# A change to a kernel

A Trainium2 kernel in Tile. Each change is traced through the code before it is run; then its result is given, and at the end why.

## The inputs

From the reference program:

~~~python
D_MODEL = 1024
BATCH = 1
SEQ = 256
DEPTH = 1
D_MIX = 2 * D_MODEL
D_SSD = D_MIX // 2
D_SC = D_MIX - D_SSD
SSD_HEADDIM = 64
SSD_HEADS = D_SSD // SSD_HEADDIM
SSD_GROUPS = 4
SSD_HPG = SSD_HEADS // SSD_GROUPS
SSD_STATE = 128
SSD_CONV = 4
D_XBC = D_SSD + 2 * SSD_GROUPS * SSD_STATE
CHUNK = 128
SC_GROUPS = 16
SC_CONV = 3
N_META = 16
META_PAD = CHUNK - N_META
IN_COLS = D_SSD + D_XBC + SSD_HEADS + 3 * D_SC
N_EXPERT_GROUPS = 4
EXPERTS_PER_GROUP = 4
N_EXPERTS = N_EXPERT_GROUPS * EXPERTS_PER_GROUP
TOP_K = 2
D_EXPERT = 512
EPS = 1e-6
kernel_name = "hymba_ssd_shortconv_hier_moe_block"
_drawn_inputs = setup_inputs
def setup_inputs(seed: int = 0) -> dict:
    key = jax.random.key(seed)
    ks = jax.random.split(key, 24)
    f32 = jnp.float32
    nrm = lambda k, shp, s: (jax.random.normal(k, shp, f32) * s)
    dt0 = jnp.exp(jax.random.uniform(ks[6], (DEPTH, SSD_HEADS), f32, np.log(1e-3), np.log(1e-1)))
    return {
        "x": jax.random.normal(ks[0], (BATCH, SEQ, D_MODEL), f32),
        "meta_tokens": nrm(ks[1], (N_META, D_MODEL), 1.0),
        "norm_mix": 1.0 + nrm(ks[2], (DEPTH, D_MODEL), 0.02),
        "w_in": nrm(ks[3], (DEPTH, D_MODEL, IN_COLS), D_MODEL ** -0.5),
        "ssd_conv_w": nrm(ks[4], (DEPTH, SSD_CONV, D_XBC), SSD_CONV ** -0.5),
        "ssd_conv_b": nrm(ks[5], (DEPTH, D_XBC), 0.02),
        "dt_bias": dt0 + jnp.log(-jnp.expm1(-dt0)),
        "A_log": jnp.log(jax.random.uniform(ks[7], (DEPTH, SSD_HEADS), f32, 1.0, 16.0)),
        "D_skip": 1.0 + nrm(ks[8], (DEPTH, SSD_HEADS), 0.1),
        "ssd_norm": 1.0 + nrm(ks[9], (DEPTH, D_SSD), 0.02),
        "sc_conv_w": nrm(ks[10], (DEPTH, SC_CONV, D_SC), SC_CONV ** -0.5),
        "sc_norm": 1.0 + nrm(ks[11], (DEPTH, D_SC), 0.02),
        "w_out": nrm(ks[12], (DEPTH, D_MIX, D_MODEL), D_MIX ** -0.5),
        "norm_ffn": 1.0 + nrm(ks[13], (DEPTH, D_MODEL), 0.02),
        "router_group_w": nrm(ks[14], (DEPTH, D_MODEL, N_EXPERT_GROUPS), D_MODEL ** -0.5),
        "router_group_b": nrm(ks[15], (DEPTH, N_EXPERT_GROUPS), 0.01),
        "router_expert_w": nrm(ks[16], (DEPTH, D_MODEL, N_EXPERTS), D_MODEL ** -0.5),
        "router_expert_b": nrm(ks[17], (DEPTH, N_EXPERTS), 0.01),
        "expert_w_gate": nrm(ks[18], (DEPTH, N_EXPERTS, D_MODEL, D_EXPERT), D_MODEL ** -0.5),
        "expert_w_up": nrm(ks[19], (DEPTH, N_EXPERTS, D_MODEL, D_EXPERT), D_MODEL ** -0.5),
        "expert_w_down": nrm(ks[20], (DEPTH, N_EXPERTS, D_EXPERT, D_MODEL), D_EXPERT ** -0.5),
        "norm_final": 1.0 + nrm(ks[21], (D_MODEL,), 0.02),
    }
def setup_inputs(seed=0):
    import zlib
    import numpy as np
    out = dict(_drawn_inputs(seed))
    spreads = {}
    factors = {'ssd_conv_b': 2.734,
     'ssd_norm': 2.791,
     'sc_norm': 4.348,
     'norm_ffn': 3.066,
     'router_group_b': 64.0,
     'router_expert_b': 6.744,
     'norm_final': 7.586}
    for name, (base, spread) in spreads.items():
        noise = np.random.default_rng([zlib.crc32(name.encode()), seed]).standard_normal(out[name].shape)
        drawn = base * np.exp(spread * noise) if base else spread * noise
        out[name] = __import__('jax').numpy.asarray(drawn.astype(out[name].dtype))
    for name, factor in factors.items():
        out[name] = (out[name] * factor).astype(out[name].dtype)
    return out
~~~

## The kernel

This version passes the check below. Parts that the changes do not touch are left out, as marked.

~~~python
import concourse.bass as bass
import concourse.tile as tile
from concourse import mybir
from concourse._compat import with_exitstack
from contextlib import ExitStack, nullcontext
F32 = mybir.dt.float32
F32R = mybir.dt.float32r
BF = mybir.dt.bfloat16
I32 = mybir.dt.int32
AF = mybir.ActivationFunctionType
OP = mybir.AluOpType
AX = mybir.AxisListType
PSUM = bass.MemoryType.PSUM
DRAM = bass.MemoryType.DRAM
L, NM, S, D = 272, 16, 256, 1024
KT = 8
# ... lines 17 to 22 stand in the diff
    return bass.AP(tensor=ap.tensor, offset=ap.offset + offset, ap=dims)
@with_exitstack
def body(ctx, tc, x, meta_tokens, norm_mix, w_in, ssd_conv_w, ssd_conv_b, dt_bias, A_log, D_skip,
         ssd_norm, sc_conv_w, sc_norm, w_out, norm_ffn, router_group_w, router_group_b,
         router_expert_w, router_expert_b, expert_w_gate, expert_w_up, expert_w_down,
         norm_final, out, dbg=None):
    nc = tc.nc
    V, A, G, T = nc.vector, nc.scalar, nc.gpsimd, nc.tensor
    ctx.enter_context(tc.manual_schedule())
    cp = ctx.enter_context(tc.tile_pool(name="consts", bufs=1))
    ps = ctx.enter_context(tc.tile_pool(name="psum", bufs=2, space=PSUM))
    dr = ctx.enter_context(tc.tile_pool(name="dram", bufs=1, space=DRAM))
    ring = ctx.enter_context(tc.tile_pool(name="ring", bufs=RING))
    def dump(name, ap):
        if dbg is not None and name in dbg:
            nc.sync.dma_start(dbg[name], ap)
    def slot(name, pool=None):
        return (pool or ring).tile([128, 2048], F32, name=name, tag="S")
    def bank(tag, name):
        return ps.tile([128, 512], F32, name=name, tag=tag, bufs=2)
    acc = [[ps.tile([128, 512], F32, name="acc%d%d" % (b, n), bufs=1) for n in range(2)] for b in range(2)]
    CH = [("B", 2048), ("C", 2560), ("xs0", 1024), ("xs1", 1536), ("z0", 0), ("z1", 512),
          ("c0", 4112), ("h0", 5136), ("b0", 3088), ("c1", 4624), ("h1", 5648), ("b1", 3600)]
    NIN = 2 * len(CH)
# ... lines 47 to 52 stand in the diff
            if pool is None:
                nload[1] += 1
            home[j] = pool
            w = slot("w%d" % j, pool)
            if j < NIN:
                w = w.rearrange("p (k c) -> p k c", k=KT)
                q = 2 if j == 0 else 1
                for i in range(q):
# ... lines 61 to 66 stand in the diff
            else:
                pair, r = divmod(j - NW, 12)
                kind, q = divmod(r, 4)
                src = (expert_w_gate, expert_w_up, expert_w_down)[kind]
                w = w.rearrange("p (s c) -> p s c", s=2)
                for c in range(0, 1024, 512 if j == NW + 95 else 1024):
                    n = 512 if j == NW + 95 else 1024
                    nc.sync.dma_start(w[:, :, c:c + n], raw(src, 2 * pair * D * 512 + 1024 * q + c,
                                                            [[4096, 128], [D * 512, 2], [1, n]]))
            stream[j] = w
    idt = cp.tile([128, 128], F32, name="idt")
    eps = cp.tile([128, 1], F32, name="eps")
    sl = cp.tile([128, CAP], F32, name="sl")
# ... lines 80 to 86 stand in the diff
    selg = cp.tile([128, 2, 4], F32, name="selg")
    eu = ExitStack()
    up = eu.enter_context(tc.tile_pool(name="upool", bufs=1, side="right"))
    es = ExitStack()
    bp = es.enter_context(tc.tile_pool(name="bconsts", bufs=1))
    wk = es.enter_context(tc.tile_pool(name="bwork", bufs=2))
    def small(name, cols=L):
        return wk.tile([128, L], F32, name=name, tag="s", bufs=3)[:, :cols]
# ... lines 95 to 157 stand in the diff
    sup = bp.tile([128, 128], BF, name="sup")
# ... lines 159 to 199 stand in the diff
        units += [(name, 2 * j + c // 2, c, t0) for c in range(4)]
    NU = len(units)
    units += [("o", NIN + k // 2, k, 0) for k in range(16)]
    at = {(u[0], u[2]): i for i, u in enumerate(units)}
    parts = {}
    def split_hi(i):
        if i >= len(units) or i in parts:
            return
        name, j, c, _ = units[i]
# ... lines 209 to 220 stand in the diff
            A.activation(parts[i][3], yt(c), AF.Copy)
    def split_lo(i):
        if i >= len(units):
# ... lines 224 to 229 stand in the diff
            V.tensor_tensor(yl, yt(c), yh.bitcast(F32), op=OP.subtract)
    def project(i):
        name, j, c, t0 = units[i]
# ... lines 233 to 239 stand in the diff
        return p
    def out_product(i, b, ns=(0, 1)):
        wh, wl, yh, yl = parts[i][1:]
        for st_, mv in ((yh, wh), (yl, wh), (yh, wl)):
            for n in ns:
                T.matmul(acc[b][n], st_[:, 128 * b:128 * (b + 1)], mv[:, 512 * n:512 * (n + 1)],
                         start=False, stop=False, skip_group_check=True)
    araw = sA[:16, 0:L]
    tm = sA[:, 288:528]
    at_, ab, ee, s2, zz = (tm[:, 48 * i:48 * i + 48] for i in range(5))
    kk = bp.tile([128, 64], F32, name="kk")
    def dt_turn():
        tp = bank("m", "tp")
        for b in range(2):
            T.transpose(tp[:, 16 * b:16 * b + 16], araw[:, 128 * b:128 * (b + 1)], idt[:16, :16])
        T.transpose(tp[:16, 32:48], araw[:, 256:272], idt[:16, :16])
# ... lines 256 to 258 left out
        V.scalar_tensor_tensor(ab, at_, -1.0, at_, op0=OP.mult, op1=OP.max)
        A.activation(ee, ab, AF.Exp, scale=-1.0)
    def dt_softplus(n):
        hp = ab
        if n == 0:
            V.tensor_scalar(s2, ee, 2.0, None, op0=OP.add)
            V.reciprocal(s2, s2)
            V.tensor_mul(s2, s2, ee)
            V.tensor_mul(zz, s2, s2)
            V.tensor_scalar(hp, zz, 1.0 / 17, None, op0=OP.mult)
        else:
            for c in ((15, 13, 11, 9), (7, 5, 3))[n - 1]:
                V.scalar_tensor_tensor(hp, hp, 1.0 / c, zz, op0=OP.add, op1=OP.mult)
    def dt_last():
        hp, dtt, dA = ab, v["dtt"], v["dA"]
        V.scalar_tensor_tensor(hp, hp, 1.0, s2, op0=OP.add, op1=OP.mult)
        V.tensor_scalar(at_, at_, 0.0, None, op0=OP.max)
        V.scalar_tensor_tensor(dtt.rearrange("p b h -> p (b h)"), hp, 2.0, at_, op0=OP.mult, op1=OP.add)
        V.scalar_tensor_tensor(dA, dtt, -1.0, ea[:, None, :].to_broadcast([128, 3, 16]), op0=OP.mult, op1=OP.mult)
    def dt_sums():
        dtt, dA = v["dtt"], v["dA"]
        kp = bank("m", "kp")
# ... lines 281 to 283 left out
        T.matmul(kp[:16, 48:64], nones, dA[:, 1], start=True, stop=False)
# ... lines 285 to 287 left out
        T.matmul(kp[:16, 496:512], dA[:, 1], ones, start=True, stop=False)
        T.matmul(kp[:16, 496:512], dA[:16, 2], upper[:16, :16], start=False, stop=True)
        aT = wk.tile([128, 512], F32, name="r", tag="r")[:16, :S]
# ... lines 291 to 293 left out
        adr = dr.tile([16, S], F32, name="adr")
        nc.sync.dma_start(adr, aT)
        for a in range(2):
            v["abc", a] = slot("abc%d" % a).rearrange("p (h q) -> p h q", h=8)
            nc.sync.dma_start(v["abc", a], raw(adr, 8 * S * a, [[0, 128], [S, 8], [1, S]]))
        dump("dtt", dtt)
        dump("aT", aT)
    dcol = bp.tile([128, 8], F32, name="dcol")
    col = bp.tile([128, 128], F32, name="col")
    sel = bp.tile([128, 2, 128], F32R, name="sel")
    wr = bp.tile([128, KT, 32], F32, name="wr")
    four = bp.tile([128, 32], F32, name="four")
# ... lines 306 to 316 left out
        V.tensor_scalar(mask, mask, 0.0, None, op0=OP.is_ge)
# ... lines 318 to 367 left out
        V.tensor_scalar(seg2, seg2, 0.0, None, op0=OP.min)
# ... lines 369 to 421 left out
        A.activation(r, q, AF.Sqrt, bias=eps)
# ... lines 423 to 425 left out
        V.tensor_tensor(rl, r, rh.bitcast(F32), op=OP.subtract)
        rr[key] = (rh, rl)
    def scaled(key, t, n, kind, i, gcol):
        q = bank("m", "nb")[:, :S]
        rows = slice(32 * i, 32 * i + 32)
# ... lines 431 to 436 left out
    def first(i, p):
        name, j, c, t0 = units[i]
        if name == "dt":
            V.tensor_scalar(araw, p[:16], dtb, None, op0=OP.add)
        elif name[0] in "BCx":
# ... lines 442 to 461 left out
    def second(i):
        name, j, c, t0 = units[i]
# ... lines 464 to 466 left out
        elif name[0] == "h":
# ... lines 468 to 470 left out
            for sh in (1, 2):
                V.scalar_tensor_tensor(y, cc[:, c, 2 - sh:258 - sh], scw[:, 2 - sh, t:t + 1], y, op0=OP.mult, op1=OP.add)
        elif name[0] == "b":
            squares(8 + 4 * int(name[1]) + c, 1)
    pre = {}
    def before(name, c, f, *a):
        pre.setdefault(at[name, c] if isinstance(name, str) else name, []).append((f, a))
# ... lines 478 to 507 left out
    before("c1", 2, sums, 0, 8, 1, 1)
# ... lines 509 to 514 left out
    HELD = [(0, 0), (0, C + 4), (0, X0 + 3), (0, C + 6), (C, Z + 13, "CX"), (C + 3, Z + 13, "CB"), (C + 3, Z + 4),
            (C + 3, Z + 10), (X0, Z + 7, ("xs", 0), 4, L), (X0 + 4, Z + 13, ("xs", 1), 4, L),
            (X0 + 3, Z + 13, "xdt", 2, D), (Z, Z + 15, "zs", 8, S), (Z + 4, at["o", 7], ("y", 0), 8, S),
            (at["h0", 0], at["o", 15], ("y", 1), 8, S), (NU - 2, END, "yp", 8, S), (Z + 1, Z + 13, ("seg", 0), 4, 400),
            (Z + 1, Z + 13, ("seg", 1), 4, 400), (Z + 16, Z + 18, ("ysq", 0), 8, S),
            (at["b0", 0], at["o", 2], ("ysq", 1), 8, S), (at["c0", 0], at["b0", 0], "cc0", 4, 258),
            (at["c1", 0], at["b1", 0], "cc1", 4, 258), (END, END)] + 3 * [(0, END)] + [(0, at["h1", 0]), (0, 0)]
    def hold(i):
        for first_, _, *a in HELD:
            if first_ == i and a:
                w = slot("h%d" % len(v))
# ... lines 526 to 530 left out
            v["cbm"] = v["CB"][:, 0:1664].rearrange("p (g q) -> p g q", g=4)
            v["seg2"] = v["CB"][:16, 1664:1920].rearrange("p (h q) -> p h q", h=16)
            v["dtt"], v["dA"] = (v["CB"][:, 1920 + 48 * a:1968 + 48 * a].rearrange("p (b h) -> p b h", b=3)
                                 for a in range(2))
    def fill(i):
# ... lines 536 to 559 stand in the diff
        hold(i)
        if name[0] == "c" and c == 0:
            cc = v["cc" + name[1]]
        split_hi(i + 2)
        if i == B + 1:
            split_hi(i + 3)
        for f, a in pre.get(i, []):
            f(*a)
        if name == "o":
# ... lines 569 to 575 stand in the diff
            p = project(i)
            split_lo(i + 2)
            if i == B + 1:
                first(i, p)
# ... lines 580 to 584 left out
        if i == NU - 1 and dbg is not None and "yn" in dbg:
            nc.sync.dma_start(dbg["yn"][:, 0:2048], v["y", 0].rearrange("p t l -> p (t l)"))
        if i == NU - 1:
            eu.close()
            right = ctx.enter_context(tc.tile_pool(name="ring2", bufs=RING2, side="right"))
            load(RING2, right)
    if dbg is not None and "yn" in dbg:
        nc.sync.dma_start(dbg["yn"][:, 2048:4096], v["y", 1].rearrange("p t l -> p (t l)"))
    hh = slot("hh").rearrange("p (b d) -> p b d", b=2)
    hT = {}
    lp, part = {}, {}
    rp = bank("m", "rp")
# ... lines 597 to 616 stand in the diff
        if q == 0:
            lp[b] = bank("pj", "lp")
        for i in range(4):
            T.matmul(lp[b][32 * i:32 * i + 32, 0:128], wr[:, 4 * q + i], hT[b, q][:, 128 * i:128 * i + 128],
                     start=(q == 0), stop=(q == 1), tile_position=(0, 32 * i))
    def logits_part(b):
        part[b] = small("part", 128)
        V.tensor_copy(part[b], lp[b][:, 0:128])
    def logits_sum(b):
        T.matmul(rp[:, 32 * b:32 * b + 32], part[b], four, start=True, stop=True)
        V.scalar_tensor_tensor(lg[:, b], rp[:, 32 * b:32 * b + 20], rs[:, b:b + 1], rbias, op0=OP.mult, op1=OP.add)
    def places(b):
        l5 = lg[:, b].rearrange("p (s i) -> p s i", i=4)
        gt = small("gt", 80).rearrange("p (s i j) -> p s i j", i=4, j=4)
        V.tensor_tensor(gt, l5[:, :, None, :].to_broadcast([128, 5, 4, 4]),
                        l5[:, :, :, None].to_broadcast([128, 5, 4, 4]), op=OP.subtract)
        V.tensor_tensor(gt, gt, lowm[:, None].to_broadcast([128, 5, 4, 4]), op=OP.is_ge)
        V.tensor_reduce(cnt[:, b], gt, axis=AX.X, op=OP.add)
        V.scalar_tensor_tensor(mem[:, b].rearrange("p (g i) -> p g i", g=4), cnt[:, b, 1:5], 1.5,
                               cnt[:, b, 0][:, :, None].to_broadcast([128, 4, 4]), op0=OP.is_lt, op1=OP.is_gt)
    def ranks(b):
        p = rp[:, 64 + 16 * b:80 + 16 * b]
        T.matmul(p, sup, mem[:, b], start=True, stop=(b == 0))
        if b:
            T.matmul(p, onesb, mem[:, 0], start=False, stop=True)
        V.scalar_tensor_tensor(rk[:, b], mem[:, b], -1024.0, p, op0=OP.mult, op1=OP.add)
    def pick(P, pair, b):
        V.tensor_tensor(P[:, b], sl[:, None].to_broadcast([128, 2, CAP]),
                        rk[:, b, 2 * pair:2 * pair + 2][:, :, None].to_broadcast([128, 2, CAP]), op=OP.is_equal)
    def gather(P, q, tag="m", b_=(0, 1), p=None):
        if p is None:
            p = bank(tag, "xp").rearrange("p (k t) -> p k t", k=4)
        for b in b_:
            for i in range(4):
                T.matmul(p[:, i], hh[:, b].rearrange("p (m k) -> p k m", k=KT)[:, 4 * q + i],
                         P[:, b].rearrange("p s c -> p (s c)"), start=(b == 0 and i == 0), stop=(b == 1), skip_group_check=True)
        return p
    def busy(n):
        for i in range(n):
            T.matmul(wp[:, 0:128], idt, idt, start=True, stop=True)
    for i in last:
# ... lines 658 to 698 stand in the diff
        T.matmul(rp[0:1, 96:112], onesb[:, 0:1], mem[:, b], start=(b == 0), stop=(b == 1))
    most = cp.tile([1, 1], F32, name="most")
    mosti = cp.tile([1, 1], I32, name="mosti")
    V.tensor_reduce(most, rp[0:1, 96:112], axis=AX.X, op=OP.max)
    V.tensor_copy(mosti, most)
    for q in range(2):
        gather(P, q, None, (1,), xp[q])
    es.close()
    wk = ctx.enter_context(tc.tile_pool(name="dwork", bufs=1, reuse_waits="tile"))
    free = []
    dump("hh", hh)
    def refill(n):
# ... lines 711 to 719 stand in the diff
        V.tensor_reduce(mx, l10, axis=AX.X, op=OP.max)
        V.tensor_tensor(ex, l10, mx[:, :, None].to_broadcast([128, 10, 4]), op=OP.subtract)
        A.activation(ex, ex, AF.Exp)
        V.tensor_scalar(top, cnt, 1.5, None, op0=OP.is_lt)
        V.memset(top[:, :, 0], 1.0)
        V.tensor_tensor(ex, ex, top.rearrange("p b s i -> p (b s) i"), op=OP.mult)
        V.tensor_reduce(den.rearrange("p b s -> p (b s)"), ex, axis=AX.X, op=OP.add)
        V.reciprocal(den, den)
        V.tensor_tensor(ex, ex, den.rearrange("p b s -> p (b s)")[:, :, None].to_broadcast([128, 10, 4]),
                        op=OP.mult)
        V.tensor_scalar(selg, cnt[:, :, 0], 0.5, None, op0=OP.is_lt)
        for b in range(2):
            V.tensor_tensor(selg[:, b], selg[:, b], den[:, b, 0:1].to_broadcast([128, 4]), op=OP.mult)
            V.tensor_tensor(comb[:, b].rearrange("p (g i) -> p g i", g=4), ex[:, 5 * b + 1:5 * b + 5],
                            selg[:, b][:, :, None].to_broadcast([128, 4, 4]), op=OP.mult)
        for i in range(3):
            V.tensor_copy(cparts[:, :, :, i], comb)
            if i < 2:
                V.tensor_tensor(comb, comb, cparts[:, :, :, i], op=OP.subtract)
    cparts = wk.tile([128, 2, NE, 3], BF, name="cparts")
    idb = idt.bitcast(BF).rearrange("p (c h) -> p c h", h=2)[:, :, 1]
    def back(P, cm):
        p = bank("m", "ptp")
        for b in range(2):
            T.matmul(p[:, 128 * b:128 * (b + 1)], P[:, b].rearrange("p s c -> p (s c)"), idb, start=True, stop=True)
        for s in range(2):
            for b in range(2):
                T.matmul(p[64 * s:64 * s + 64, 256:259], P[:, b, s], cm[:, b, s], start=(b == 0), stop=(b == 1),
                         tile_position=(0, 64 * s))
        PT = wk.tile([128, S], F32R, name="PT", tag="PT")
        ws = wk.tile([128, 1], F32, name="ws", tag="ws")
        A.activation(PT, p[:, 0:256], AF.Copy)
        V.tensor_reduce(ws, p[:, 256:259], axis=AX.X, op=OP.add)
        return PT, ws
    def half_product(o, X, w, k, c, first_, last_):
        for s in range(2):
            T.matmul(o[64 * s:64 * s + 64], X[:, 128 * k + 64 * s:128 * k + 64 * s + 64], w[:, s, c],
                     start=first_, stop=last_, tile_position=(0, 64 * s))
    def turned(hb, hd=None):
        hbk = hb.rearrange("p (m k) -> p k m", k=4)
        p = bank("m", "hbp")
        for k in range(4):
            T.transpose(p[:, 128 * k:128 * (k + 1)], hbk[:, k], idt)
        if hd is None:
            hd = wk.tile([128, 512], F32, name="hd", tag="Yl")
        V.tensor_copy(hd, p)
        return hd
    def weighed(y, ws, Y=None):
        Yh, Yl = Y or [wk.tile([128, 512], F32R, name=n, tag=n) for n in ("Yh", "Yl")]
        A.activation(Yh, y, AF.Copy, scale=ws)
        V.scalar_tensor_tensor(Yl, y, ws, Yh.bitcast(F32), op0=OP.mult, op1=OP.subtract)
        return Yh, Yl
    def scatter(b, n, PT, Y, stop=False):
        for part in Y:
            T.matmul(acc[b][n], PT[:, 128 * b:128 * (b + 1)], part, start=False,
                     stop=stop and part is Y[-1], skip_group_check=True)
    def fin_part(q):
        p = bank("pj", "fp")
        for i in range(4):
            T.matmul(p[:, 128 * i:128 * i + 128], on1, dg[:, 4 * q + i], start=True, stop=True)
        V.tensor_copy(fin.rearrange("p (m k) -> p k m", k=KT)[:, 4 * q:4 * q + 4],
                      p.rearrange("p (k m) -> p k m", k=4))
    def w_of(pair, kind, q):
        return stream[NW + 12 * pair + 4 * kind + q]
# ... lines 784 to 798 stand in the diff
    for b in range(2):
        A.activation(hparts[0][b], hh[:, b], AF.Copy)
        if b == 0:
            A.activation(ws0, eps, AF.Silu)
        V.tensor_tensor(hh[:, b], hh[:, b], hparts[0][b], op=OP.subtract)
        A.activation(hparts[1][b], hh[:, b], AF.Copy)
        V.tensor_tensor(rem[b], hh[:, b], hparts[1][b], op=OP.subtract)
    for b in range(2):
        A.activation(hparts[2][b], rem[b], AF.Copy)
    def gather3(P, X, q):
        p = bank("pj", "xp").rearrange("p (k t) -> p k t", k=4)
        for i in range(4):
            for j in range(3):
                for b in range(2):
                    T.matmul(p[:, i], hparts[j][b].rearrange("p (m k) -> p k m", k=KT)[:, 4 * q + i],
                             P[:, b].rearrange("p s c -> p (s c)"), start=(j == b == 0), stop=(j == 2 and b == 1))
        rows(X, p, q)
    dump("comb", comb)
    done = [NW]
    def used(n):
        for i in range(n):
            free.append(home[done[0]])
            done[0] += 1
        refill(n)
    def over():
        with tc.For_i(0, NE // 2, 1) as iv:
            w = []
            for kind, src in enumerate((expert_w_gate, expert_w_up, expert_w_down)):
                for q in range(4):
                    wt = slot("over%d%d" % (kind, q), free[len(w)]).rearrange("p (s c) -> p s c", s=2)
                    for e in range(2):
                        a = src[0, bass.ds(iv * 2 + e, 1)].rearrange("e a b -> (e a b)").rearrange("(p m) -> p m", p=128)
                        nc.sync.dma_start(wt[:, e], a[:, 1024 * q:1024 * q + 1024])
                    w.append(wt)
            wo = slot("overh", free[12])
            yo = slot("overy", free[13])
            Yo = [yo[:, 512 * i:512 * i + 512].bitcast(F32R) for i in range(2)]
            hbo, Po = wo[:, 0:512], wo[:, 512:640].bitcast(BF).rearrange("p (b s c) -> p b s c", b=2, s=2)
            rkd = wo[:, 648:652].rearrange("p (b s) -> p b s", b=2)
            V.tensor_copy(rkd, rk[:, :, bass.ds(iv * 2, 2)])
            cmd = wo[:, 640:646].bitcast(BF).rearrange("p (b s i) -> p b s i", b=2, s=2)
            V.tensor_copy(cmd, cparts[:, :, bass.ds(iv * 2, 2)])
            for r in range(1, S // CAP):
                V.tensor_scalar(rkd, rkd, float(CAP), None, op0=OP.subtract)
                V.tensor_tensor(Po, sl[:, None, None].to_broadcast([128, 2, 2, CAP]),
                                rkd[:, :, :, None].to_broadcast([128, 2, 2, CAP]), op=OP.is_equal)
                Xo = wk.tile([128, KT, 128], F32, name="X")
# ... lines 846 to 848 left out
                for kind in range(2):
                    g = bank("pj", "gu")
                    for k in range(KT):
                        half_product(g, Xo.rearrange("p k t -> p (k t)"), w[4 * kind + k // 2], k,
                                     slice(k % 2 * 512, k % 2 * 512 + 512), k == 0, k == KT - 1)
                    if kind == 0:
                        A.activation(hbo, g, AF.Silu)
# ... lines 856 to 858 left out
                for n in range(2):
                    y = bank("m", "yd")
# ... lines 861 to 869 left out
    for pair in range(8):
        last = pair == 7
# ... lines 872 to 893 left out
                    Pn = wk.tile([128, 2, 2, CAP], BF, name="P", bufs=2)
# ... lines 895 to 902 left out
        PT, ws = back(P, cparts[:, :, 2 * pair:2 * pair + 2])
        if not last:
            X = wk.tile([128, KT, 128], F32, name="X")
# ... lines 906 to 909 left out
        if not last:
            gather3(Pn, X, 1)
            P = Pn
# ... lines 913 to 923 left out
        def rest(PT=PT, ws=ws, y=ys[1], Y=Y):
# ... lines 925 to 930 left out
    w = wk.tile([128, KT, 128], F32R, name="X").rearrange("p k t -> p (k t)")
# ... lines 932 to 984 left out
~~~

## The check

Each version is built for the chip and then run in the instruction-level simulator with its race detector on. The run must end, and the outputs must be finite and agree with the reference within bounds. A version can fail by a data race, a semaphore race, a deadlock, NaN or inf, wrong values, a read of memory that it has not written, or a refusal by the build. The simulator fills memory that was never written with NaN and refuses most reads of bytes that still belong to an earlier tile. Tile gives a tile its slot at its first write; tiles of one tag take their slots in the order in which the code first writes them, while other ready work may be reordered; a deadlock over slots is found when the kernel is built.

## Change 1, to the kernel above

~~~diff
--- before.py
+++ after.py
@@ -17,6 +17,7 @@
 NE, CAP = 16, 64
 EPS = 1e-6
 RING, RING2 = 21, 3
+DUM = 5
 def on_pool(name, c):
     return name not in ("o", "dt") and c % 2 == (name != "c1")
 def raw(ap, offset, dims):
@@ -47,6 +48,7 @@
     NW = NIN + 8
     stream, home = {}, {}
     nload = [0, 0]
+    between = []
     def load(n, pool=None):
         for j in range(nload[0], min(nload[0] + n, NW + 96)):
             nload[0] += 1
@@ -61,6 +63,9 @@
                     nc.sync.dma_start(w[:, :, i * (256 // q):(i + 1) * (256 // q)],
                                       raw(w_in, CH[j // 2][1] + 256 * (j % 2) + i * (256 // q),
                                           [[6160, 128], [128 * 6160, KT], [1, 256 // q]]))
+                    for a in between[:3]:
+                        nc.sync.dma_start(*a)
+                    del between[:3]
             elif j < NW:
                 w = w.rearrange("p (k c) -> p k c", k=2)
                 nc.sync.dma_start(w, raw(w_out, (j - NIN) * 256 * D, [[D, 128], [128 * D, 2], [1, D]]))
@@ -80,7 +85,6 @@
     gf = cp.tile([128, KT], F32, name="gf")
     rk = cp.tile([128, 2, NE], F32, name="rk")
     comb = cp.tile([128, 2, NE], F32, name="comb")
-    G.iota(sl, pattern=[[1, CAP]], base=-1024, channel_multiplier=0, allow_small_or_imprecise_dtypes=True)
     fcol = cp.tile([128, KT], F32, name="fcol")
     lg = cp.tile([128, 2, 20], F32, name="lg")
     cnt = cp.tile([128, 2, 5, 4], F32, name="cnt")
@@ -95,63 +99,67 @@
     v = {}
     xt = slot("xt").rearrange("p (b d) -> p b d", b=2)
     sA = slot("sA")
-    gmix, mt = sA[:, 0:1024], sA[:NM, 1024:2048]
+    gmix = sA[:, 0:1024]
+    mt, gmt, mu, blocks = (sA[:, 1024 + 128 * i:1152 + 128 * i] for i in range(4))
+    ends = sA[:, 1536:1552]
     st = slot("sB")
     pr, jp, half, half2 = (st[:, 128 * i:128 * i + 128] for i in range(4))
     selr = st[:, 512:768].rearrange("p (a c) -> p a c", a=2)
     wdt = st[:, 768:896].rearrange("p (k c) -> p k c", k=KT)
-    wdp = st[:, 1024:2048].rearrange("p (k c) -> p k c", k=KT)
     sC = slot("sC")
     Bt = sC[:, 0:1088].rearrange("p (g t) -> p g t", g=4)
     mask = sC[:, 1088:1488]
     upper, nupper, below = (sC[:, 1488 + 128 * i:1616 + 128 * i] for i in range(3))
+    zero = sC[:, 1968:1969]
     wer = st[:, 896:1024].rearrange("p (k c) -> p k c", k=KT)
     wgr = sC[:, 1872:1904].rearrange("p (k c) -> p k c", k=KT)
-    nc.sync.dma_start(mt, meta_tokens)
-    nc.sync.dma_start(xt[:, 0, :], raw(x, 0, [[D, 128], [1, D]]))
-    nc.sync.dma_start(gmix, raw(norm_mix, 0, [[0, 128], [1, D]]))
-    nc.sync.dma_start(xt[:, 1, :], raw(x, 128 * D, [[D, 128], [1, D]]))
+    nc.sync.dma_start(mt, raw(meta_tokens, 0, [[128, 128], [1, 128]]))
+    for b in range(2):
+        for n in range(2):
+            nc.sync.dma_start(xt[:, b, 512 * n:512 * n + 512], raw(x, 128 * D * b + 512 * n, [[D, 128], [1, 512]]))
+        if b == 0:
+            nc.sync.dma_start(gmt, raw(norm_mix, 0, [[0, 16], [128, 8], [1, 128]]))
+            nc.sync.dma_start(gmix, raw(norm_mix, 0, [[0, 128], [1, D]]))
     nc.sync.dma_start(wdt, raw(w_in, 3072, [[6160, 128], [128 * 6160, KT], [1, 16]]))
-    load(1)
     dtb = bp.tile([16, 1], F32, name="dtb")
-    nc.sync.dma_start(dtb, raw(dt_bias, 0, [[1, 16], [1, 1]]))
+    dsk = bp.tile([2, 8], F32, name="dsk")
+    rbias = bp.tile([128, 20], F32, name="rbias")
+    alog, ea, ones, nones = (sC[:, 1904 + 16 * i:1920 + 16 * i] for i in range(4))
+    norms = bp.tile([128, 8], F32, name="norms")
     row = lambda p, n: raw(p, 0, [[128, n], [1, 128]])
-    for p, a, n in ((ssd_conv_b, 0, 16), (ssd_conv_w, 16, 64), (sc_conv_w, 80, 24), (ssd_norm, 104, 8),
-                    (sc_norm, 112, 8), (norm_ffn, 120, 8)):
-        nc.sync.dma_start(pr[a:a + n, :], row(p, n))
-    alog, ea, ones, nones = (sC[:, 1904 + 16 * i:1920 + 16 * i] for i in range(4))
-    norms = bp.tile([128, 6], F32, name="norms")
-    nc.sync.dma_start(alog, raw(A_log, 0, [[0, 128], [1, 16]]))
-    load(5)
-    dsk = bp.tile([2, 8], F32, name="dsk")
-    nc.sync.dma_start(dsk, raw(D_skip, 0, [[1, 2], [2, 8]]))
-    nc.sync.dma_start(gf, raw(norm_ffn, 0, [[KT, 128], [1, KT]]))
-    nc.sync.dma_start(fcol, raw(norm_final, 0, [[KT, 128], [1, KT]]))
-    nc.sync.dma_start(wgr, raw(router_group_w, 0, [[4, 128], [512, KT], [1, 4]]))
-    nc.sync.dma_start(wer, raw(router_expert_w, 0, [[16, 128], [2048, KT], [1, 16]]))
-    rbias = bp.tile([128, 20], F32, name="rbias")
-    nc.sync.dma_start(rbias[:, 0:4], raw(router_group_b, 0, [[0, 128], [1, 4]]))
-    nc.sync.dma_start(rbias[:, 4:20], raw(router_expert_b, 0, [[0, 128], [1, 16]]))
+    between += [(pr[a:a + n, :], row(p, n)) for p, a, n in (
+        (ssd_conv_b, 0, 16), (ssd_conv_w, 16, 64), (sc_conv_w, 80, 24), (ssd_norm, 104, 8), (sc_norm, 112, 8),
+        (norm_ffn, 120, 8))]
+    between += [(dtb, raw(dt_bias, 0, [[1, 16], [1, 1]])), (alog, raw(A_log, 0, [[0, 128], [1, 16]])),
+                (dsk, raw(D_skip, 0, [[1, 2], [2, 8]])), (gf, raw(norm_ffn, 0, [[KT, 128], [1, KT]])),
+                (fcol, raw(norm_final, 0, [[KT, 128], [1, KT]])),
+                (wgr, raw(router_group_w, 0, [[4, 128], [512, KT], [1, 4]])),
+                (wer, raw(router_expert_w, 0, [[16, 128], [2048, KT], [1, 16]])),
+                (rbias[:, 0:4], raw(router_group_b, 0, [[0, 128], [1, 4]])),
+                (rbias[:, 4:20], raw(router_expert_b, 0, [[0, 128], [1, 16]]))]
+    load(6)
+    G.iota(jp, pattern=[[1, 128]], base=0, channel_multiplier=-1, allow_small_or_imprecise_dtypes=True)
     V.memset(eps, EPS)
+    V.tensor_scalar(idt, jp, 0.0, None, op0=OP.is_equal)
     warm = bp.tile([128, 1], F32, name="warm")
     A.activation(warm, eps, AF.Sqrt)
-    G.iota(jp, pattern=[[1, 128]], base=0, channel_multiplier=-1, allow_small_or_imprecise_dtypes=True)
     G.iota(half[:2], pattern=[[1, 128]], base=64, channel_multiplier=-64, allow_small_or_imprecise_dtypes=True)
     G.iota(mask[:, 0:256], pattern=[[1, 256]], base=16, channel_multiplier=-1, allow_small_or_imprecise_dtypes=True)
     G.iota(mask[:, 256:400], pattern=[[1, 144]], base=0, channel_multiplier=-1, allow_small_or_imprecise_dtypes=True)
     lowm = bp.tile([128, 4, 4], F32, name="lowm")
     G.iota(lowm, pattern=[[1, 4], [-1, 4]], base=0, channel_multiplier=0, allow_small_or_imprecise_dtypes=True)
-    G.memset(wdp, 0.0)
+    V.memset(zero, 0.0)
     onesb = bp.tile([128, 128], BF, name="onesb")
     V.memset(onesb, 1.0)
     V.memset(ones, 1.0)
     V.memset(nones, -1.0)
+    f0 = slot("f0").bitcast(F32R)
+    G.iota(sl, pattern=[[1, CAP]], base=-1024, channel_multiplier=0, allow_small_or_imprecise_dtypes=True)
     mean = bp.tile([128, 2, 32], F32, name="mean")
     V.memset(mean[:, 0], 1.0 / 256)
     V.memset(mean[:, 1], 0.0)
     V.memset(mean[0:64, 1, 0:16], 1.0 / 64)
     V.memset(mean[64:128, 1, 16:32], 1.0 / 64)
-    V.tensor_scalar(idt, jp, 0.0, None, op0=OP.is_equal)
     V.tensor_scalar(upper, jp, 0.0, None, op0=OP.is_ge)
     V.tensor_scalar(nupper, jp, 0.0, -1.0, op0=OP.is_ge, op1=OP.mult)
     V.tensor_scalar(below, jp, 0.0, None, op0=OP.is_lt)
@@ -159,41 +167,53 @@
     V.tensor_scalar(sup, jp, 0.0, None, op0=OP.is_gt)
     uh = up.tile([128, KT, L], F32R, name="uh")
     ul = up.tile([128, KT, L], F32R, name="ul")
-    rows_of = {0: (xt[:, 0], 128, NM), 1: (xt[:, 1], 128, NM + 128), 2: (mt, NM, 0)}
     un, rr = {}, {}
     un01 = slot("un")
-    def u_rstd(b):
-        src, rows, _ = rows_of[b]
-        un[b] = mt if b == 2 else un01[:, 1024 * b:1024 * b + 1024]
-        ss = norms[:, b:b + 1]
-        A.activation((un01[:, 1024:2048] if b == 2 else un[b])[:rows], src, AF.Square, accum_out=ss[:rows])
-        r = norms[:, 3 + b:4 + b]
-        A.activation(r[:rows], ss[:rows], AF.Sqrt, bias=eps[:rows], scale=1.0 / D)
-        rr[b] = r
+    def u_squares(b):
+        un[b] = un01[:, 1024 * b:1024 * b + 1024]
+        for n in range(2):
+            c = slice(512 * n, 512 * n + 512)
+            A.activation(un[b][:, c], xt[:, b, c], AF.Square, accum_out=norms[:, 3 * n + b:3 * n + b + 1])
+    def u_root(b):
+        rr[b] = r = norms[:, b:b + 1]
+        V.tensor_scalar(r, r, 1.0 / D, EPS, op0=OP.mult, op1=OP.add)
+        A.activation(r, norms[:, 3 + b:4 + b], AF.Sqrt, bias=r, scale=1.0 / D)
     def u_scale(b):
-        src, rows, _ = rows_of[b]
-        V.reciprocal(rr[b][:rows], rr[b][:rows])
-        V.scalar_tensor_tensor(un[b][:rows], src, rr[b][:rows], gmix[:rows], op0=OP.mult, op1=OP.mult)
-    def x_part(b):
+        V.reciprocal(rr[b], rr[b])
         for n in range(2):
-            T.matmul(acc[b][n], idt, xt[:, b, 512 * n:512 * (n + 1)], start=True, stop=False, skip_group_check=True)
-    def u_turn(b):
-        _, rows, t0 = rows_of[b]
-        ps_ = []
-        for q in range(2):
-            p = bank(("pj", "m")[q], "up").rearrange("p (k t) -> p k t", k=4)[:, :, :rows]
-            for i in range(4):
-                k = 4 * q + i
-                T.transpose(p[:, i], un[b][:rows, k * 128:(k + 1) * 128], idt[:rows, :rows])
-            ps_.append(p)
-        for q, p in enumerate(ps_):
-            A.activation(uh[:, 4 * q:4 * q + 4, t0:t0 + rows], p, AF.Copy)
-        return ps_
-    def u_low(b, ps_):
-        _, rows, t0 = rows_of[b]
-        for q, p in enumerate(ps_):
-            V.tensor_tensor(ul[:, 4 * q:4 * q + 4, t0:t0 + rows], p,
-                            uh[:, 4 * q:4 * q + 4, t0:t0 + rows].bitcast(F32), op=OP.subtract)
+            c = slice(512 * n, 512 * n + 512)
+            V.scalar_tensor_tensor(un[b][:, c], xt[:, b, c], rr[b], gmix[:, c], op0=OP.mult, op1=OP.mult)
+    def m_sums():
+        A.activation(mu, mt, AF.Square, accum_out=norms[:, 2:3])
+        T.matmul(acc[1][1][:, 0:1], blocks, norms[:, 2:3], start=True, stop=True)
+    def m_scale():
+        r = norms[:, 5:6]
+        A.activation(r, acc[1][1][:, 0:1], AF.Sqrt, bias=eps, scale=1.0 / D)
+        V.reciprocal(r, r)
+        V.scalar_tensor_tensor(mu, mt, r, gmt, op0=OP.mult, op1=OP.mult)
+    def m_turn():
+        p = acc[1][1][:, 128:256]
+        T.transpose(p, mu, idt)
+        p = p.rearrange("f (t k) -> f k t", k=KT)
+        A.activation(uh[:, :, 0:NM], p, AF.Copy)
+        return p
+    def m_low(p):
+        V.tensor_tensor(ul[:, :, 0:NM], p, uh[:, :, 0:NM].bitcast(F32), op=OP.subtract)
+    def x_part(b, n, c0=0, c1=512):
+        T.matmul(acc[b][n][:, c0:c1], idt, xt[:, b, 512 * n + c0:512 * n + c1], start=(c0 == 0), stop=False,
+                 skip_group_check=True)
+    def u_turn(b, q):
+        t0 = NM + 128 * b
+        p = bank(("pj", "m")[q], "up").rearrange("p (k t) -> p k t", k=4)
+        for i in range(4):
+            k = 4 * q + i
+            T.transpose(p[:, i], un[b][:, k * 128:(k + 1) * 128], idt)
+        A.activation(uh[:, 4 * q:4 * q + 4, t0:t0 + 128], p, AF.Copy)
+        return p
+    def u_low(b, q, p):
+        t0 = NM + 128 * b
+        V.tensor_tensor(ul[:, 4 * q:4 * q + 4, t0:t0 + 128], p,
+                        uh[:, 4 * q:4 * q + 4, t0:t0 + 128].bitcast(F32), op=OP.subtract)
     units = [("dt", 0, 0, 0)]
     for j, (name, _) in enumerate(CH):
         t0 = {"B": 0, "C": 12, "x": 0, "z": NM, "c": 14, "h": 14, "b": NM}[name[0]]
@@ -209,12 +229,13 @@
         if name == "o":
             src = stream[j][:, c % 2]
         else:
-            src = wdp if name == "dt" else stream[j][:, :, c % 2 * 128:c % 2 * 128 + 128]
-        f = slot("f%d" % i).bitcast(F32R)
+            src = wdt if name == "dt" else stream[j][:, :, c % 2 * 128:c % 2 * 128 + 128]
+        f = slot("f%d" % i).bitcast(F32R) if i else f0
         h, l = f[:, 0:1024], f[:, 1024:2048]
         if name != "o":
             h, l = (t.rearrange("p (k c) -> p k c", k=KT) for t in (h, l))
-        A.activation(h, src, AF.Copy)
+        m = slice(0, 128 if i or name == "o" else 16)
+        A.activation(h if name == "o" else h[:, :, m], src, AF.Copy)
         parts[i] = [src, h, l]
         if name == "o":
             parts[i] += [v["yp"][:, 2 * (c % 4) + a].bitcast(F32R) for a in range(2)]
@@ -224,6 +245,8 @@
             return
         name, j, c, _ = units[i]
         src, h, l = parts[i][:3]
+        if i == 0:
+            h, l = h[:, :, 0:16], l[:, :, 0:16]
         (G if on_pool(name, c) else V).tensor_tensor(l, src, h.bitcast(F32), op=OP.subtract)
         if name == "o":
             yh, yl = parts[i][3:]
@@ -233,7 +256,7 @@
         _, wh, wl = parts.pop(i)
         p = bank("pj", "p_%s_%d" % (name, c))[:, :L - t0]
         n = 0
-        for st_, mv in ((wh, uh), (wh, ul), (wl, uh)):
+        for st_, mv in ((wh, uh), (wl, uh), (wh, ul)):
             for k in range(KT):
                 T.matmul(p, st_[:, k, :], mv[:, k, t0:], start=(n == 0), stop=(n == 3 * KT - 1))
                 n += 1
@@ -536,24 +559,37 @@
         used = lambda k: min((k + 1) // 2, NW)
         left = lambda k: RING - sum(h[0] <= k <= h[1] for h in HELD) + used(k)
         load(max(0, min(left(k) for k in range(i + 1, END + 1)) - nload[1]))
-    u_rstd(2)
-    u_rstd(0)
+    V.tensor_reduce(ends, idt.rearrange("p (t k) -> p t k", k=KT), axis=AX.X, op=OP.add)
+    V.tensor_copy(blocks.rearrange("p (t k) -> p t k", k=KT), ends[:, :, None].to_broadcast([128, NM, KT]))
+    for i in range(DUM):
+        T.matmul(acc[0][0][:, 0:128], idt, idt, start=True, stop=True)
+    V.tensor_copy(f0, zero.to_broadcast([128, 2048]))
+    t = {}
+    m_sums()
+    x_part(0, 0)
+    u_squares(0)
+    u_root(0)
+    m_scale()
+    x_part(0, 1, 0, 256)
+    mp = m_turn()
+    x_part(0, 1, 256, 512)
     u_scale(0)
-    u_scale(2)
-    x_part(0)
-    u_rstd(1)
-    V.tensor_copy(wdp[:, :, 0:16], wdt)
-    t0_ = u_turn(0)
+    m_low(mp)
+    u_squares(1)
+    u_root(1)
+    for q in range(2):
+        t[0, q] = u_turn(0, q)
+    x_part(1, 0)
+    x_part(1, 1)
     u_scale(1)
-    t2_ = u_turn(2)
-    x_part(1)
     split_hi(0)
-    u_low(0, t0_)
-    u_low(2, t2_)
     split_lo(0)
-    t1_ = u_turn(1)
+    for q in range(2):
+        t[1, q] = u_turn(1, q)
+    for b in range(2):
+        for q in range(2):
+            u_low(b, q, t[b, q])
     split_hi(1)
-    u_low(1, t1_)
     split_lo(1)
     fill(-1)
     for i, (name, j, c, t0) in enumerate(units):
@@ -569,7 +605,7 @@
             if c == 0:
                 second(i - 1)
             split_lo(i + 2)
-            if c < 13:
+            if c < 14:
                 for b in range(2):
                     out_product(i, b)
         else:
@@ -597,20 +633,23 @@
     ss = bp.tile([128, 2, 2], F32, name="ssh")
     rs = bp.tile([128, 2], F32, name="rsh")
     mem = bp.tile([128, 2, NE], BF, name="mem")
-    last = [NU + 13, NU + 14, NU + 15]
-    def h_copy(b, n):
-        h = hh[:, b, 512 * n:512 * n + 512]
-        (V.tensor_copy if n == 0 else A.copy)(h, acc[b][n])
+    last = [NU + 14, NU + 15]
+    def h_copy(b, n, c0=0, c1=512):
+        (V.tensor_copy if n == 0 else A.copy)(hh[:, b, 512 * n + c0:512 * n + c1], acc[b][n][:, c0:c1])
+    def h_squares(b, n):
         A.activation(small("sq", 256).bitcast(BF), acc[b][n], AF.Square, accum_out=ss[:, b, n:n + 1])
-    def h_turn(b, q):
-        p = bank("pj", "hTp")
-        for i in range(4):
-            T.transpose(p[:, 128 * i:128 * i + 128], hh[:, b, 128 * (4 * q + i):128 * (4 * q + i + 1)], idt)
-        hT[b, q] = wk.tile([128, 512], F32, name="r", tag="r")
-        V.tensor_copy(hT[b, q], p)
+    def h_turn(b, q, i0=0, i1=4, tag="pj"):
+        p = bank(tag, "hTp")[:, 0:128 * (i1 - i0)]
+        for i in range(i0, i1):
+            T.transpose(p[:, 128 * (i - i0):128 * (i - i0) + 128], hh[:, b, 128 * (4 * q + i):128 * (4 * q + i + 1)],
+                        idt)
+        if i0 == 0:
+            hT[b, q] = wk.tile([128, 512], F32, name="r", tag="r")
+        V.tensor_copy(hT[b, q][:, 128 * i0:128 * i1], p)
+    def h_root(b):
+        V.tensor_scalar(rs[:, b:b + 1], ss[:, b, 0:1], 1.0 / D, EPS, op0=OP.mult, op1=OP.add)
+        A.activation(rs[:, b:b + 1], ss[:, b, 1:2], AF.Sqrt, bias=rs[:, b:b + 1], scale=1.0 / D)
     def h_rstd(b):
-        V.tensor_add(rs[:, b:b + 1], ss[:, b, 0:1], ss[:, b, 1:2])
-        A.activation(rs[:, b:b + 1], rs[:, b:b + 1], AF.Sqrt, bias=eps, scale=1.0 / D)
         V.reciprocal(rs[:, b:b + 1], rs[:, b:b + 1])
         A.activation(hh[:, b], hh[:, b], AF.Copy, scale=rs[:, b:b + 1])
     def logits(b, q):
@@ -658,41 +697,48 @@
         out_product(i, 0)
     for n in range(2):
         h_copy(0, n)
+        h_squares(0, n)
     for i in last:
         out_product(i, 1, (0,))
     h_copy(1, 0)
+    h_squares(1, 0)
+    load(1)
     for q in range(2):
         h_turn(0, q)
-    h_rstd(0)
-    for i in last[:2]:
-        out_product(i, 1, (1,))
-        load(1)
+    h_root(0)
+    out_product(last[0], 1, (1,))
+    load(1)
     for q in range(2):
         logits(0, q)
     logits_part(0)
+    h_rstd(0)
     h_turn(1, 0)
     logits_sum(0)
-    out_product(last[2], 1, (1,))
+    out_product(last[1], 1, (1,))
     load(2)
-    h_copy(1, 1)
     places(0)
+    h_copy(1, 1, 0, 256)
+    h_copy(1, 1, 256, 512)
+    h_squares(1, 1)
     logits(1, 0)
     wp = bank("m", "wp")
     busy(2)
-    h_turn(1, 1)
+    h_turn(1, 1, 0, 2)
     ranks(0)
+    h_turn(1, 1, 2, 4)
     busy(3)
+    h_root(1)
     logits(1, 1)
     busy(2)
     P = bp.tile([128, 2, 2, CAP], F32, name="P")
+    logits_part(1)
     pick(P, 0, 0)
-    logits_part(1)
     h_rstd(1)
     logits_sum(1)
     xp = [gather(P, q, ("m", "pj")[q], (0,)) for q in range(2)]
     places(1)
     ranks(1)
-    busy(0)
+    busy(2)
     pick(P, 0, 1)
     A.activation(selg[:, 0, 0:1], eps, AF.Exp)
     for b in range(2):
@@ -711,9 +757,8 @@
         for i in range(n):
             if nload[0] < NW + 96:
                 load(1, free.pop(0))
-    def weights():
+    def weights(tm):
         l10 = lg.rearrange("p b (s i) -> p (b s) i", i=4)
-        tm = wk.tile([128, S], F32, name="tm", tag="PT")
         mx, den = tm[:, 0:10], tm[:, 10:20].rearrange("p (b s) -> p b s", b=2)
         ex = tm[:, 20:60].rearrange("p (s i) -> p s i", i=4)
         top = tm[:, 60:100].rearrange("p (b s i) -> p b s i", b=2, i=4)
@@ -784,15 +829,16 @@
     def rows(X, p, q):
         V.tensor_tensor(X[:, 4 * q:4 * q + 4], p, gf[:, 4 * q:4 * q + 4][:, :, None].to_broadcast([128, 4, 128]),
                         op=OP.mult)
+    h3 = wk.tile([128, 2, D], BF, name="h3")
+    tm = wk.tile([128, S], F32, name="tm", tag="PT")
     X = wk.tile([128, KT, 128], F32, name="X")
     for q in range(2):
         rows(X, xp[q], q)
-    weights()
+    weights(tm)
     ws0 = wk.tile([128, 1], F32, name="ws", tag="ws")
     P = wk.tile([128, 2, 2, CAP], BF, name="P", bufs=2)
     for b in range(2):
         pick(P, 0, b)
-    h3 = wk.tile([128, 2, D], BF, name="h3")
     hb0, hb1 = (hh[:, b].bitcast(BF).rearrange("p (j d) -> p j d", j=2) for b in range(2))
     hparts = [[h3[:, 0], hb0[:, 0]], [h3[:, 1], hb0[:, 1]], [hb1[:, 0], hb1[:, 1]]]
     rem = [wk.tile([128, 512], F32R, name="rem", tag=t).bitcast(BF) for t in ("Yh", "Yl")]
~~~

### Trace

1. Hunks in order.
- `DUM = 5`, the count of warm-up matmuls into `acc[0][0]`.
- `between` list; `load` issues three queued DMAs after each `w_in` DMA.
- The `sl` iota moves down.
- `sA` is recut: `mt, gmt, mu, blocks` of 128 columns from 1024, `ends` at 1536:1552. `wdp` goes, `zero` is `sC[:, 1968]`. `x` loads in halves, small DMAs are queued, `load(6)`, `norms` has 8 columns, new slot `f0` of tag "S".
- The norm functions are rewritten; the meta path uses bank `acc[1][1]`; `x_part` takes a column range; `u_turn` works per `q` on tags "pj", "m".
- `split_hi`, `split_lo`: unit 0 uses `f0`, columns 0:16.
- `project`: product order.
- Prologue reordered.
- `c < 14`, `last` has two units; `h_copy`, `h_squares`, `h_turn`, `h_root` are split.
- Tail reordered.
- `tm` and `h3` declarations move.

2. Does `load(6)` drain `between`? It holds 6 + 9 = 15 entries. j=0 has q=2 and issues two DMAs, so 6 entries. j=1, 2, 3 take 3 each, total 15. All are issued inside `load(6)`, ahead of every reader in code order.

3. Meta layout. `mt` = `[[128,128],[1,128]]`: partition p = 8t+k holds token t, features 128k to 128k+127. `gmt` = `[[0,16],[128,8],[1,128]]` gives partition 8t+k the slice `norm_mix[128k:]`, which matches. The repeat is on the source, which the Trainium skill, DMA: Bandwidth & Descriptors, allows. `ends[p,t]` sums `idt[p, 8t:8t+8]`, so it is 1 where p//8 = t. `blocks[p, 8t+k] = ends[p,t]`. The matmul gives `out[m]` = the sum of `norms[p,2]` over the eight partitions of m's token, the full 1024-feature sum. The transpose gives `p[f, 8t+k]`, and `"f (t k) -> f k t"` yields [128, 8, 16], the shape of `uh[:, :, 0:NM]`. Feature 128k+f agrees with the `w_in` pattern.

4. `norms` columns. `u_squares` writes 3n+b: b=0 gives 0 and 3, b=1 gives 1 and 4. The meta path uses 2 and 5. `u_root` forms r = s0/D + EPS, then sqrt(s1/D + r), with a distinct input column and the bias in the output column. The value is sqrt((s0+s1)/D + EPS). Columns 6 and 7 are never read. `h_root` has the same form on `ss` and `rs`.

5. Overlaps in shared slots. `nones` ends at 1904+64 = 1968, so `zero` is free and is written by `V.memset(zero, 0.0)`. `araw` and `tm` lie in `sA[:, 0:528]`, over `gmix` as before, and their first write follows `u_scale(1)`. `ends` at 1536 starts where `blocks` ends.

6. Do the PSUM written-bits survive? The Trainium skill, PSUM — Partial Sum Buffer, states that a first matmul clears the bits of the whole bank on the quadrants written, and that a later matmul overwrites where the bit is clear.
- `acc[0][0]`: five dummies, then `x_part(0, 0)` with start over 0:512. All bits end set.
- `acc[0][1]`: `x_part(0, 1, 0, 256)` starts and clears the bank. `x_part(0, 1, 256, 512)` has `start=False` and overwrites clear columns. `m_turn` between them writes `acc[1][1]`, another bank.
- `acc[1][1]`: `m_scale` reads column 0, `m_turn` writes 128:256, `m_low(mp)` reads it, and only then `x_part(1, 1)` starts over 0:512. These are reads and a later write of one tile, which Tile orders by bank.
Each bank holds x with bits set before `out_product` adds.

7. Slots of "pj" and "m", two each. `u_turn(0,0)` and `u_turn(1,0)` take both "pj"; `u_turn(0,1)` and `u_turn(1,1)` take both "m". All four are freed by `u_low`. On VectorE `u_low` stands behind `split_lo(0)` at most, which needs `split_hi(0)` on ScalarE and no bank. `project(0)` waits for a freed "pj" without a cycle.

8. Unit 0. `V.tensor_copy(f0, zero.to_broadcast([128, 2048]))` writes all of `f0` under its F32R view. `split_hi(0)` writes `h[:, :, 0:16]` from `wdt` [128, 8, 16], and `split_lo(0)` the same columns of `l`. `project` reads all 128 columns, the rest zero. `parts[0]` keeps the full views. The three products are unchanged as a set, and start and stop follow `n`.

9. Ring count. Before `fill(-1)` the old code took xt, sA, sB, sC, six w, un, f0, f1: 13 tiles. The new code takes the same 13. First writes run sA, xt, sB or w0, sC, further w, then `f0` ahead of `un01`. All fit into 21, and `nload[1]` is 6 in both, so `fill` computes the same numbers.

10. Tail products and loads. Unit NU+13 now runs in the loop with both b, and `last` covers 14 and 15: b=0 both n, b=1 n=0, then `last[0]` and `last[1]` for n=1. All sixteen are covered. `yp` rotates on c % 4; c=14, 15 use 2 and 3, split at i = NU+12 and NU+13, after c=10, 11 were consumed. Loads total 1+1+2 = 4, as before. Is the first `load(1)` early? In the old code it came while f13 (just finished), f14, f15 were the split tiles; now f13 is finished inside the loop, and f14, f15 are live. The free count is the same. The lines giving `END` are left out.

11. Tail order. `h_rstd(0)` scales `hh[:, 0]` after `h_turn(0, q)` has read it, and before `logits_sum(0)` reads `rs`. For b=1: `h_copy(1,1,0,256)` fills `hh[:,1,512:768]` for `h_turn(1,1,0,2)`, and the second half fills 768:1024 for i = 2, 3, written to `hT[1,1][:, 256:512]`. `h_root(1)` follows both squares. Banks "pj": `lp[1]` holds one slot until `logits_part(1)`. The second `h_turn(1,1,...)` needs the slot of the first, released by its VectorE copy, which precedes the `ranks(0)` VectorE step and depends only on earlier TensorE work. The chain ends. Banks "m": `rp` and `wp`, then `gather` q=0 asks for a third tile. The new `busy(2)` after `ranks(1)` writes `wp` again.

12. Does that `busy(2)` close a cycle? Tag "m" has `bufs=2`. `rp = bank("m", "rp")` is read as late as `V.tensor_reduce(most, rp[0:1, 96:112], ...)`, after the gather. `wp = bank("m", "wp")` is the second slot. `gather(P, 0, "m", (0,))` calls `bank("m", "xp")` and its first matmul needs a free slot. In the old code the last write of `wp` was the `busy(2)` after `logits(1, 1)`, and `busy(0)` issued nothing, so `wp` was released in time. Now `wp` lives until the `busy(2)` behind `ranks(1)`. On TensorE the code order is gather, `ranks(1)`, `busy(2)`, and the Trainium skill, TensorE: Matmul & The Clock Gate, states that matmuls start in program order. The kernel runs under `tc.manual_schedule()`, which points to code order being kept. The gather then waits for `wp` or `rp`, and the last users of both stand behind it on the same engine.

13. Moved declarations. `h3` and `tm` are declared earlier, but slots come at the first write; `tm` is still written in `weights`, before any `PT`.

14. Weighing. Steps 2 to 10 and 13 close. The fault is step 12: three live tiles on tag "m" with two slots. It dissolves if the scheduler moves the last two `busy` matmuls, whose inputs are ready, ahead of the gather; the Trainium skill does not say whether the manual schedule permits this. With code order kept the cycle is certain and the build finds it. The forecast is a deadlock over PSUM slots.

Verdict before the run: it deadlocks (chance of passing: 33 in 100).

### Result

The version deadlocked.

~~~text
DeadlockException: Deadlock detected!
Tile xp_2613 (needed by I-2614, InstMatmult from kernel.py::690) is waiting for a slot of tag 'm' of pool 'psum' (bufs=2); all of that tag's slots are held by rp_2483, wp_2580.
If the tiles on a line above must be live at the same time, raise bufs= for their tag or give some of them another tag.
  line 1027, in kernel: with tile.TileContext(nc) as tc:
~~~

## Trying a fix

Step 12 found this fault: `xp_2613`, whose first matmul is I-2614, is the `gather` tile on tag 'm', and `rp_2483` and `wp_2580` fill its bufs=2. The repair must let `wp_2580` end before the gather while keeping two warm-up matmuls after `ranks(1)`.

~~~diff
--- before.py
+++ after.py
@@ -739,4 +739,5 @@
     places(1)
     ranks(1)
+    wp = bank("pj", "wp")
     busy(2)
     pick(P, 0, 1)
~~~

The old `wp` now ends with the `busy(2)` after `logits(1, 1)`, so `xp` can take its slot. On tag "pj" only the second `xp` is live by then: `logits_part(1)` has read `lp[1]`, and the last `hTp` was copied out. The new tile is never read and ends after its two matmuls, so later "pj" tiles are not blocked. PSUM stays at eight banks. The remaining risk is a second fault that the build stop hid. Chance of passing: 82 in 100.

The patched version passed the check.

The run confirms the forecast: no slot deadlock and no second fault in the simulator; the patched version was not run on a chip. The patch cures the fault for the check and keeps `busy(2)`, giving up nothing of the change. The cause's "must let `wp_2580` end before the gather" is too strong: aiming every `busy` at spare columns of `rp`, with no `wp`, would also leave two tiles on tag "m".

## Why change 1 failed

The deciding rule is the one that the message applies: a tile keeps its slot until its last user, so a first write that waits for a slot deadlocks when every holder still has a user that must come after it. Before the change the call after `ranks(1)` was `busy(0)`, which issues no matmul. `wp` therefore ended ahead of the gather, and `xp` inherited its slot.

On a chip. The build stops while the instructions are being ordered, so no program exists and nothing reaches a chip.

The trace in hindsight. Step 12 decided it, and the first result settles step 14's doubt: the last two `busy` matmuls were not moved ahead of the gather.

Step 7 is false in "`u_low` stands behind `split_lo(0)` at most". On VectorE it also follows `u_scale(1)`, which needs no bank, so the conclusion holds. Step 9 has the order of first writes wrong: `w1` is written before `sC`, whose first write is the queued `alog` DMA issued behind `w1`. Its count of 13 tiles before `fill(-1)` stands. Step 12 is false in "the last users of both stand behind it on the same engine": the last user of `rp` is `V.tensor_reduce(most, rp[0:1, 96:112], ...)` on VectorE. That read depends on TensorE writes of `rp` that stand behind the gather, so the cycle holds.

Step 10 rested on the left-out `END`, and step 12 guessed at what `tc.manual_schedule()` does. The first build stopped before any value was computed. The patched version leaves the lines of steps 3 to 6 and 8 as they were, and its pass bears out their results as a whole.

To carry over. When a change adds a later use of a pooled tile, even a dummy matmul count going from 0 to 2, recount the tiles of that tag live at each first write against `bufs`. Check whether each holder still has a user that must come after the waiting instruction, on the same engine or through a dependency.
